# A change to a kernel

A Trainium2 kernel in Tile for eight cores. Each change is traced through the code before it is run; then its result is given, and at the end why.

## The inputs

From the reference program:

~~~python
D_MODEL = 1024
BATCH = 1
SEQ = 128
DEPTH = 2
DEC_BATCH = 1
DEC_SEQ = 512
PAST_LEN = 128
GRID_W = 64
HEAD_DIM = 64
N_HEADS = 8
N_KV_HEADS = 2
GROUP = N_HEADS // N_KV_HEADS
ATTN_W = N_HEADS * HEAD_DIM
KV_W = N_KV_HEADS * HEAD_DIM
WINDOW = 128
BLOCK = 128
HY_W = 512
FILT_EMB = 33
FILT_BANDS = (FILT_EMB - 1) // 2
FILT_HIDDEN = 64
D_FF = 2816
CONV_W = 3
ROPE_BASE = 10000.0
LN_EPS = 1e-5
DEEPNORM_ALPHA = (2 * DEPTH) ** 0.25
DEEPNORM_BETA = (8 * DEPTH) ** -0.25
IN_COLS = ATTN_W + 2 * KV_W + 3 * HY_W + 2 * D_MODEL
SPLITS = [ATTN_W, ATTN_W + KV_W, ATTN_W + 2 * KV_W, ATTN_W + 2 * KV_W + 3 * HY_W,
          ATTN_W + 2 * KV_W + 3 * HY_W + D_MODEL]
kernel_name = 'hybrid_dit_swa_hyena_deepnorm_step'
~~~

The reference program's inputs, by name, type and shape, before any split over the cores:

~~~text
x_prompt: bfloat16 [1, 128, 1024]
x_sample: bfloat16 [1, 512, 1024]
cache_k: bfloat16 [1, 2, 128, 2, 64]
cache_v: bfloat16 [1, 2, 128, 2, 64]
c: bfloat16 [1, 1024]
c_ctx: bfloat16 [1024]
w_ada: bfloat16 [2, 1024, 6144]
b_ada: bfloat16 [2, 6144]
w_in: bfloat16 [2, 1024, 4352]
attn_sink: bfloat16 [2, 8]
hy_conv_w: bfloat16 [2, 3, 1536]
hy_conv_b: bfloat16 [2, 1536]
filt_w1: bfloat16 [2, 33, 64]
filt_b1: bfloat16 [2, 64]
filt_freq1: bfloat16 [2, 64]
filt_w2: bfloat16 [2, 64, 64]
filt_b2: bfloat16 [2, 64]
filt_freq2: bfloat16 [2, 64]
filt_w3: bfloat16 [2, 64, 1024]
hy_bias: bfloat16 [2, 512]
w_pa: bfloat16 [2, 512, 1024]
w_pb: bfloat16 [2, 512, 1024]
w_out: bfloat16 [2, 1024, 1024]
ln1_g: bfloat16 [2, 1024]
ln1_b: bfloat16 [2, 1024]
w_up: bfloat16 [2, 1024, 5632]
ffn_conv_w: bfloat16 [2, 3, 2816]
ffn_conv_b: bfloat16 [2, 2816]
w_down: bfloat16 [2, 2816, 1024]
ln2_g: bfloat16 [2, 1024]
ln2_b: bfloat16 [2, 1024]
~~~

## The kernel

This version passes the check below. Parts that the changes do not touch are left out, as marked.

~~~python
import math
import numpy as np
import concourse.bass as bass
from concourse import mybir
BF = mybir.dt.bfloat16
F32 = mybir.dt.float32
I32 = mybir.dt.int32
AF = mybir.ActivationFunctionType
OP = mybir.AluOpType
AX = mybir.AxisListType
import ml_dtypes
BF_NP = ml_dtypes.bfloat16
# ... lines 13 to 17 left out
def input_shard_spec():
    a = ("core_a", "core_b", "hbm")
    return {
# ... lines 21 to 25 left out
        "hy_bias": (None, a),
        "w_pa": (None, None, a),
        "w_pb": (None, None, a),
# ... lines 29 to 36 stand in the diff
    }
def _tables():
    t = {}
    t["ident"] = np.eye(128).astype(BF_NP)
# ... lines 41 to 70 left out
    C, S = dft(512)
# ... lines 72 to 77 left out
    def feats(L):
# ... lines 79 to 83 left out
    tp, fp = feats(128)
# ... lines 85 to 87 left out
    win = np.zeros((8, 128, 5, 2, 64), np.float32)
# ... lines 89 to 101 left out
def segs(c0, c1):
    out = []
    if c0 < 128:
        out.append((c0, min(c1, 128), 1))
    if c1 > 128:
        out.append((max(c0, 128), c1, 0))
    return out
UCH = [(0, 384), (384, 640)]
DCH = [(0, 383), (383, 640)]
# ... lines 111 to 115 left out
def kernel(tc, ins, outs):
    nc = tc.nc
    tabs = {k: nc.inline_tensor(v, name="tab_" + k) for k, v in _tables().items()}
    pid = nc.partition_id()
    kvh = pid // 4
    mm_ = nc.tensor.matmul
    V = nc.vector
    S = nc.scalar
# ... lines 124 to 126 left out
    with es:
        P1 = es.enter_context(tc.sbuf_pool(name="p1", bufs=1))
        P2 = es.enter_context(tc.sbuf_pool(name="p2", bufs=2))
        PW = es.enter_context(tc.sbuf_pool(name="pw", bufs=1))
        PA = es.enter_context(tc.sbuf_pool(name="pa", bufs=2))
        PS = es.enter_context(tc.psum_pool(name="ps", bufs=1))
        def psum(tag, dt=F32, w=512):
            return PS.tile([128, w], dt, name="ps_" + tag, tag="ps", bufs=8)
        gate_on = [None]
        def dma(out, in_, eng=None):
            i = (eng or nc.sync).dma_start(out=out, in_=in_)
            if gate_on[0] is not None:
                tc.add_manual_dep(i.ins, gate_on[0].ins.name, SYNC, reason="throttle")
            return i
# ... lines 141 to 147 left out
        ident = P1.tile([128, 128], BF, name="ident")
# ... lines 149 to 160 left out
        def load_const(nm, shape, view, dt=BF):
            t = P1.tile(shape, dt, name="c_" + nm)
            dma(t[:], view)
            cst[nm] = t
            return t
# ... lines 166 to 172 left out
        hcw = ins["hy_conv_w"].rearrange("l j c -> j l c")
        hcb = ins["hy_conv_b"]
        sink = P1.tile([128, 2], BF, name="sink")
        hyb = P1.tile([1, 2, 64], BF, name="hyb")
        def vrow(r, n, w0, w1, src):
            t, o = (vb1, 0) if r < 8 else (vb2, 8)
            dma(t[2 * (r - o):2 * (r - o) + 2 * n, w0:w1], src, nc.gpsimd)
        def vectors_a():
            vrow(0, 3, 0, 64, hcw[:, :, bass.ds(pid * 64 + 512, 64)])
            vrow(0, 3, 64, 128, hcw[:, :, bass.ds(pid * 64, 64)])
            vrow(3, 1, 0, 64, hcb[:, bass.ds(pid * 64 + 512, 64)])
            vrow(3, 1, 64, 128, hcb[:, bass.ds(pid * 64, 64)])
            vrow(4, 3, 0, 64, hcw[:, :, bass.ds(pid * 64 + 1024, 64)])
            vrow(7, 1, 0, 64, hcb[:, bass.ds(pid * 64 + 1024, 64)])
            dma(sink[:], ins["attn_sink"].rearrange("l o -> o l").to_broadcast([128, 2]), nc.gpsimd)
            dma(hyb[:], ins["hy_bias"][:, :].unsqueeze(0), nc.gpsimd)
        def vectors_b():
# ... lines 190 to 197 stand in the diff
                vrow(17 + i, 1, 0, w, ins["ffn_conv_b"][:, i * 128:i * 128 + w])
        fw = []
        for l in range(2):
            w1b = P1.tile([33, 64], BF, name=f"w1b{l}")
# ... lines 202 to 210 stand in the diff
        win_src = [0] * 2
        def load_win_a(l):
            t = PW.tile([128, 8, 640], BF, name="win", tag="win")
            load_win_c(l, t, ((256, pid * 64 + 1792), (320, kvh * 64 + 640)))
            return t
        def load_win_c(l, t, cols):
            src = ins["w_in"][l].rearrange("(k p) n -> p k n", p=128)
            for o, off in cols:
                dma(t[:, :, o:o + 64], src[:, :, bass.ds(off, 64)])
        def load_win_r(l, t):
            load_win_c(l, t, ((128, pid * 64 + 1280), (192, pid * 64 + 768), (0, kvh * 64 + 512), (64, pid * 64)))
        def load_win_b(l, t):
            src = ins["w_in"][l].rearrange("(k p) n -> p k n", p=128)
            dma(t[:, :, 384:512], src[:, :, bass.ds(pid * 128 + 2304, 128)])
            dma(t[:, :, 512:640], src[:, :, bass.ds(pid * 128 + 3328, 128)])
        onesdf = P1.tile([128, 1], F32, name="onesdf")
        V.memset(onesdf[:], 1.0 / 1024)
        dmy = P1.tile([128, 1], F32, name="dmy")
        onesd = P1.tile([128, 1], BF, name="onesd")
        V.memset(onesd[:], 1.0 / 1024)
        tp = psum("sm", BF, 1024)
# ... lines 232 to 238 left out
        V.tensor_tensor(out=cT[:, 2:4, :], in0=cF[:], in1=cT[:, 0:2, :], op=OP.subtract)
        vt = P1.tile([128, 72], F32, name="vt")
        vta = P1.tile([128, 12], F32, name="vta")
        tp = psum("sm", BF, 1024)
# ... lines 243 to 245 left out
        def vec_filt():
            tp = psum("sm", BF, 1024)
            nc.tensor.transpose(tp[:, 0:8], vbf[:], ident[0:8, 0:8])
            V.tensor_copy(vtf[:], tp[:, 0:8])
        def vec_a():
            tp = psum("sm", BF, 1024)
# ... lines 252 to 255 left out
        def vec_b():
            tp = psum("sm", BF, 1024)
# ... lines 258 to 260 left out
        def vcol(r, l, p0=0, p1=128):
            return vt[p0:p1, 2 * r + l:2 * r + l + 1]
        modv = [P1.tile([128, 6, 2], F32, name=f"modv{l}") for l in range(2)]
        def ada_chunk(l, s):
# ... lines 265 to 268 left out
            add, mul = (1.0, None) if s in (1, 4) else (0.0, 0.5 if s == 2 else None)
# ... lines 270 to 289 left out
        def corr(l, which_ln, W, nc_):
            h = nc_ // 2
            cp = P1.tile([4, nc_], BF, name=f"crp{l}{which_ln}", tag="crp")
            cs = P1.tile([4, nc_], BF, name=f"crs{l}{which_ln}", tag="crs")
            E = eab[l, which_ln]
            for q in range(2):
                ps = psum("at")
                for k in range(8):
                    mm_(ps[0:40, :h], E[:, k, :], W[:, k, q * h:(q + 1) * h], start=k == 0, stop=k == 7)
                S.copy(cp[:, q * h:(q + 1) * h], ps[0:4, :h])
                V.tensor_copy(cs[:, q * h:(q + 1) * h], ps[32:36, :h])
            crt[l, which_ln] = (cs, cp)
        def corr_mm(ps, p, key, o, c0, c1):
            sg = segs(c0, c1)
            for i, (s0, s1, w) in enumerate(sg):
                mm_(ps[0:p, s0 - c0:s1 - c0], crt[key][w][:, o:o + p], lnr["rw"][c0][:, s0 - c0:s1 - c0], start=False, stop=True, skip_group_check=True)
        agb = P1.tile([128, 8], F32, name="agb")
        sinkf = P1.tile([128, 2], F32, name="sinkf")
        sinkp = P1.tile([128, 2], F32, name="sinkp")
        ax = P2.tile([128, 640], F32, name="ax", tag="ax")
        xp = psum("mm", BF, 1024)
        for i in range(5):
            nc.tensor.transpose(xp[:, i * 128:(i + 1) * 128], xt[:, i, :], ident[:])
# ... lines 313 to 322 stand in the diff
        hmod = S.mul(ax[:], xp[:, 0:640], ALPHA)
        def pair(nm, ch):
            return [P1.tile([128, 8, c1 - c0], BF, name=f"{nm}{i}") for i, (c0, c1) in enumerate(ch)]
        e1 = [pair("e1a", [(0, 384), (383, 640)]), pair("e1b", DCH)]
        e2, e3, e4 = pair("e2", UCH), pair("e3", UCH), pair("e4", UCH)
        e5 = pair("e5", DCH)
        est = [[P1.tile([128, 8, 10], F32, name=f"est{a}{b}") for b in range(2)] for a in range(2)]
# ... lines 330 to 332 left out
        def gather(dst, src, pattern="R p f -> S p R f", mode="repeat"):
            cc, sems = cc_box
            s = sems.pop(0)
            inc = cc.remote_dma_broadcast_einops(dst, src, remote_sem=s, **{mode: pattern})
            cc.wait_inc(s, inc, acquire=[dst])
# ... lines 338 to 342 left out
                nc.gpsimd.memset(z[:, p:p + 1], 0.0)
        vectors_a()
        GG = [None, None]
# ... lines 346 to 381 stand in the diff
            psA = psum("mm")
            psB = psum("mm")
            w3v = fw[l][2][:].rearrange("k d c -> k (d c)")
            for q in range(5):
                h, c = divmod(q * 128, 384)
                o = psB[:, c:c + 128] if h else psA[:, c:c + 128]
                mm_(o, h2[h * 64:(h + 1) * 64, c:c + 128], w3v[h * 64:(h + 1) * 64], start=True, stop=True)
            wv = cst["win"]
            V.tensor_tensor(out=hw[:, 0:3, :], in0=psA[:, 0:384].rearrange("p (a b) -> p a b", a=3), in1=wv[:, 0:3, :], op=OP.mult)
            V.tensor_tensor(out=hw[:, 3:5, :], in0=psB[:, 0:256].rearrange("p (a b) -> p a b", a=2), in1=wv[:, 3:5, :], op=OP.mult)
            for i in (0, 1):
                V.tensor_tensor(out=hw[0:1, i, 0:64], in0=hw[0:1, i, 0:64], in1=hyb[:, l, :], op=OP.add)
            hsd = P1.tile([128, 2, 5, 64], BF, name="fhsd", tag="fhsd")
            V.tensor_tensor(out=hsd[:, 0], in0=hw[:, :, 0:64], in1=hw[:, :, 64:128], op=OP.add)
            V.tensor_tensor(out=hsd[:, 1], in0=hw[:, :, 64:128], in1=hw[:, :, 0:64], op=OP.subtract)
            fst[l] = hsd
        def filt_dft(l):
            hsd = fst[l]
            ps = psum("mm")
            D = cst["dft"]
            for cs in range(2):
                for j in range(4):
                    o = cs * 256 + j * 64
                    for i in range(4):
                        mm_(ps[:, o:o + 64], D[:, cs, i, j * 128:(j + 1) * 128], hsd[:, cs, 1 + i, :], start=i == 0, stop=i == 3)
            g = P1.tile([128, 768], F32, name=f"GG{l}", tag="GG")
            S.copy(g[:, 0:512], ps[:])
            V.tensor_copy(g[:, 512:768], ps[:, 0:256])
            GG[l] = g
            ps = psum("mm")
            Dp = cst["dftp"]
            for cs in range(2):
                mm_(ps[:, cs * 64:cs * 64 + 64], Dp[:, cs, :], hsd[:, cs, 0, :], start=True, stop=True)
            g = P1.tile([128, 192], F32, name=f"GGp{l}", tag="GGp")
            V.tensor_copy(g[:, 0:128], ps[:, 0:128])
            V.tensor_copy(g[:, 128:192], ps[:, 0:64])
            GGp[l] = g
# ... lines 419 to 431 left out
        def load_pab(l):
            t = PW.tile([128, 8, 128], BF, name="wpab", tag="wpab")
            dma(t[0:64], ins["w_pa"][l].rearrange("(k p) n -> p k n", p=64))
            dma(t[64:128], ins["w_pb"][l].rearrange("(k p) n -> p k n", p=64))
            t2 = PW.tile([128, 8, 128], BF, name="wout", tag="wout")
            dma(t2[:], ins["w_out"][l].rearrange("(k p) n -> p k n", p=128))
            return t, t2
        def load_up(l):
            t = PW.tile([128, 8, 704], BF, name="wup", tag="wup")
            src = ins["w_up"][l].rearrange("(k p) n -> p k n", p=128)
            dma(t[:, :, 0:352], src[:, :, bass.ds(pid * 352, 352)])
            dma(t[:, :, 352:704], src[:, :, bass.ds(pid * 352 + 2816, 352)])
            return t
        def load_dn(l):
            t2 = PW.tile([128, 3, 1024], BF, name="wdn", tag="wdn")
# ... lines 447 to 469 stand in the diff
            w = P2.tile([128, 7, 5], F32, name="lw", tag="lw")
# ... lines 471 to 477 stand in the diff
            V.tensor_scalar(out=wi[:, 0:m], in0=ve.bitcast(I32), scalar1=1, scalar2=None, op0=OP.logical_shift_right)
            V.tensor_scalar(out=y0.bitcast(I32), in0=wi[:, 0:m], scalar1=-1.0, scalar2=float(0x5F3759DF), op0=OP.mult, op1=OP.add)
            V.tensor_tensor(out=q, in0=y0, in1=y0, op=OP.mult)
            V.tensor_scalar(out=ys, in0=y0, scalar1=0.375, scalar2=None, op0=OP.mult)
# ... lines 482 to 487 stand in the diff
            return sc
        def ln_rows(sc, ranges):
            c0 = ranges[0][0]
            tl = [t for r in ranges for t in lntiles(*r)]
            n = ranges[-1][1] - c0
            pt = psum("at", BF, 1024)
            for i, t in enumerate(tl):
                nc.tensor.transpose(pt[0:4, i * 128:(i + 1) * 128], sc[:, i, :], ident[:])
            rw = P2.tile([4, 640], BF, name="rw", tag="rw")
            m = len(tl)
            f = m if tl[-1] - c0 == (m - 1) * 128 else m - 1
            V.tensor_copy(rw[:, :f * 128], pt[0:4, :f * 128])
            if f < m:
                V.tensor_copy(rw[:, f * 128:n], pt[0:4, m * 128 - (n - f * 128):m * 128])
            return rw, c0, ranges
        def ln_rows2(t):
            rw, c0, ranges = t
            for r0, r1 in ranges:
                pr = psum("at")
                mm_(pr[:, :r1 - r0], cst["sel"][:, 0, :], rw[:, r0 - c0:r1 - c0], start=True, stop=True)
                S.copy(rbc[:, r0:r1], pr[:, :r1 - r0])
                lnr["rw"][r0] = rw[:, r0 - c0:r1 - c0]
        def ln_apply(yf, c0, c1, eng=None):
            n = c1 - c0
            pm = psum("at")
            mm_(pm[:, :n], cst["sel"][:, 1, :], lnr["rw"][c0], start=True, stop=True)
            t1 = P2.tile([128, 384], F32, name="t1", tag="t1", bufs=3)
            V.tensor_tensor(out=t1[:, :n], in0=yf[:, c0:c1], in1=pm[:, :n], op=OP.subtract)
            (eng or V).tensor_tensor(out=t1[:, :n], in0=t1[:, :n], in1=rbc[:, c0:c1], op=OP.mult)
            return t1
# ... lines 518 to 526 left out
        def ip_mm(l, ci, j, B):
            c0, c1 = DCH[ci]
            n = c1 - c0
            src = e1[l][ci]
            W = win_t[l]
            ps = psum("mm")
            for k in range(8):
                i = mm_(ps[:, :n], W[:, k, j * 128:(j + 1) * 128], src[:, k, 0:n], start=k == 0, stop=k == 7)
                marks.setdefault(("in", l), i)
                if j == 3:
                    marks.setdefault(("gate", l), i)
            ipp[ci, j] = ps
        def ip_ev(l, ci, j, B):
# ... lines 540 to 586 left out
        def ip(l, ci, j, B):
            ip_mm(l, ci, j, B)
            ip_ev(l, ci, j, B)
# ... lines 590 to 618 left out
            V.scalar_tensor_tensor(out=B["uv"][0:64, c0:c1], in0=p2[0:64, :n], scalar=vcol(7, l, 0, 64), in1=B["xx"][0:64, c0:c1],
                                   op0=OP.add, op1=OP.mult)
        def uv_trans(l, B, b0, b1):
            tp = psum("at", BF, 1024)
            m = b1 - b0
            for i in range(m):
                nc.tensor.transpose(tp[:, i * 128:(i + 1) * 128], B["uv"][:, (b0 + i) * 128:(b0 + i + 1) * 128], ident[:])
# ... lines 626 to 638 left out
        def hy_prod(l, B, sample):
# ... lines 640 to 647 left out
            yf = P1.tile([128, 2, wd], BF, name="yf", tag=f"yf{nf}")
# ... lines 649 to 651 left out
        def hy_idft_mm(l, B, sample):
            nf = 4 if sample else 1
            n = 512 if sample else 128
            yf = hst[sample]
# ... lines 656 to 666 left out
        def att_scores(l, B, bs):
            ckT, cv = layer_w[l]["ctx"]
            st = []
# ... lines 670 to 735 left out
        def kv_prep(l, B):
            tp = psum("sm", BF, 1024)
            nc.tensor.transpose(tp[:, 0:64], B["kq"][0:64, 0:128], ident[0:64, 0:64])
            kvt = P2.tile([128, 128], BF, name="kvt", tag="kvt")
            V.tensor_copy(kvt[:, 0:64], tp[:, 0:64])
            V.tensor_copy(kvt[:, 64:128], B["uvT"][:, 0, 64:128])
            B["kvt"] = kvt
        def kv_out(l, B):
            gather(ekv[:], B["kvt"][:])
            for r in (0, 4):
                nc.sync.dma_start(out=outs[2][0, l, :, r // 4, :], in_=ekv[:, r, 0:64])
                nc.sync.dma_start(out=outs[3][0, l, :, r // 4, :], in_=ekv[:, r, 64:128])
        def proj(l, B, ci):
            c0, c1 = UCH[ci]
            n = c1 - c0
            wpab, wout = layer_w[l]["pab"]
            pa = psum("mm")
            pb = psum("mm")
            for r in range(8):
                marks["proj", l, ci] = mm_(pa[:, :n], wpab[0:64, r, :], e2[ci][0:64, r, :], start=r == 0, stop=r == 7)
                mm_(pb[:, :n], wpab[64:128, r, :], e2[ci][64:128, r, :], start=r == 0, stop=r == 7)
            ta = P2.tile([128, 384], F32, name="ma", tag="t1", bufs=3)
            tb = P2.tile([128, 512], F32, name="mb", tag="t2", bufs=1)
            V.scalar_tensor_tensor(out=ta[:, :n], in0=B["g"][:, 0, c0:c1], scalar=1.0, in1=pa[:, :n], op0=OP.add, op1=OP.mult)
            V.scalar_tensor_tensor(out=tb[:, :n], in0=B["g"][:, 1, c0:c1], scalar=1.0, in1=pb[:, :n], op0=OP.add, op1=OP.mult)
            V.tensor_tensor(out=B["mg"][:, c0:c1], in0=ta[:, :n], in1=tb[:, :n], op=OP.add)
            gather(e3[ci][:], B["mg"][:, c0:c1])
        def out_mm(l, B, ci):
            c0, c1 = UCH[ci]
            n = c1 - c0
            wpab, wout = layer_w[l]["pab"]
            po = psum("mm")
            for r in range(8):
                mm_(po[:, :n], wout[:, r, :], e3[ci][:, r, :], start=r == 0, stop=r == 7)
# ... lines 770 to 785 stand in the diff
            n = c1 - c0
            wup, wdn = layer_w[l]["up"], layer_w[l].get("dn")
            p = 128 if i < 2 else 96
            for w in which:
                ps = psum("mm")
                for k in range(8):
                    x = mm_(ps[0:p, :n], wup[:, k, w * 352 + i * 128:w * 352 + i * 128 + p], e4[ci][:, k, :], start=k == 0, stop=k == 7)
# ... lines 793 to 795 left out
        def up_e1(l, B, ci, i):
            c0, c1 = UCH[ci]
            d0, d1 = DCH[ci]
# ... lines 799 to 809 left out
        def up_e2(l, B, ci, i):
# ... lines 811 to 814 left out
            for s0, s1, w in segs(d0, d1):
                a = zc(s0)
                m = s1 - s0
                for r in range(3):
                    mm_(pc[0:p, s0 - d0:s1 - d0], t[0:p, 3 * i + r, 0:p], zg[i][0:p, a + r - 1:a + r - 1 + m], start=r == 0, stop=r == 2)
            ge = P2.tile([128, 384], BF, name="ge", tag="ge")
            S.activation(ge[0:p, :d1 - d0], pc[0:p, :d1 - d0], AF.Gelu, bias=vcol(17 + i, l, 0, p))
            cvs[ci, i] = ge
        def up_e3(l, B, ci, i):
            d0, d1 = DCH[ci]
            p = 128 if i < 2 else 96
            V.tensor_tensor(out=B["u2"][0:p, i, d0:d1], in0=cvs[ci, i][0:p, :d1 - d0], in1=B["val"][i][0:p, d0:d1], op=OP.mult)
        def down(l, B, ci, ds=range(8)):
            c0, c1 = DCH[ci]
            n = c1 - c0
            wup, wdn = layer_w[l]["up"], layer_w[l].get("dn")
            for d in ds:
                ps = psum("at")
# ... lines 833 to 839 stand in the diff
            if ds[-1] == 7:
                gather(e5[ci][:], B["pt"][:, :, c0:c1], "R p S f -> S p R f", "rearrange")
        def post_mm(l, B, ci):
            c0, c1 = DCH[ci]
            n = c1 - c0
            ps = psum("mm")
            for r in range(8):
                mm_(ps[:, :n], ident[:], e5[ci][:, r, :], start=r == 0, stop=r == 7)
            for s0, s1, w in segs(c0, c1):
                V.scalar_tensor_tensor(out=B["ax2"][:, s0:s1], in0=ps[:, s0 - c0:s1 - c0], scalar=modv[l][:, 5, w:w + 1],
                                       in1=B["ax2"][:, s0:s1], op0=OP.mult, op1=OP.add)
# ... lines 851 to 882 stand in the diff
            B["q"] = P1.tile([64, 640], BF, name="q", tag="q")
            B["k"] = P1.tile([64, 640], BF, name="k", tag="k")
            B["uv"] = P1.tile([128, 640], BF, name="uv", tag="uv")
            B["uvT"] = P1.tile([128, 5, 128], BF, name="uvT", tag="uvT")
            B["xx"] = P1.tile([128, 640], BF, name="xx", tag="xx")
# ... lines 888 to 890 left out
            B["fo"] = P1.tile([128, 640], BF, name="fo", tag="kq")
            B["h2"] = P2.tile([128, 640], BF, name="h2", tag="h")
            B["hn"] = P2.tile([128, 640], BF, name="hn", tag="h")
# ... lines 894 to 899 stand in the diff
                B["axn"] = P2.tile([128, 640], F32, name="axn", tag="ax")
            return B
        def warm(n):
            ps = psum("at")
# ... lines 904 to 910 stand in the diff
                    ip_mm(l, a[0], a[1], B)
                    gate.append(a)
                    break
            def g_ev():
                while gate:
                    a = gate.pop(0)
                    ip_ev(l, a[0], a[1], B)
# ... lines 918 to 921 left out
            hy_prod(l, B, False)
            dp = att_norm(sp, mp)
# ... lines 924 to 958 stand in the diff
            corr(l, 1, layer_w[l]["up"], 704)
            run("e")
# ... lines 961 to 967 stand in the diff
            sc = ln_chain(5, est[0][0])
            table(AF.Gelu)
            up_mm(l, B, 0, 0)
            run("c")
            rw = ln_rows(sc, UCH)
            up_mm(l, B, 0, 1, (0,))
            ln_rows2(rw)
            run("k")
# ... lines 976 to 986 left out
            run("m")
# ... lines 988 to 991 left out
            up_e2(l, B, 1, 0)
            up_e1(l, B, 1, 1)
# ... lines 994 to 999 stand in the diff
            up_e1(l, B, 1, 2)
            up_e3(l, B, 1, 1)
            up_e2(l, B, 1, 2)
# ... lines 1003 to 1012 stand in the diff
            cc_box[0] = cc
            cc_box[1] = list(cc.sems)
# ... lines 1015 to 1020 stand in the diff
            load_const("cos", [128, 512], tabs["cos"][:, :])
            load_const("sin", [128, 512], tabs["sin"][:, :])
            load_const("dft", [128, 2, 4, 512], tabs["dft"][:, :, :, :])
            ctx0 = load_ctx(0)
            load_const("dftp", [128, 4, 128], tabs["dftp"][:, :, :])
            load_const("mask", [128, 256], tabs["mask"][:, :])
            load_ada(0, 3)
            load_ada(0, 4)
            load_const("idft", [128, 2, 4, 512], tabs["idft"][:, :, :, :])
            load_win_b(0, win_t[0])
# ... lines 1031 to 1048 stand in the diff
            filt_w3(0)
            table(AF.Exp)
            ip_mm(0, 0, 0, B0)
            ip_mm(0, 1, 0, B0)
            uv_trans(0, B0, 0, 5)
            layer_w[0] = {"ctx": ctx_fin(0, ctx0), "pab": pab0, "up": up0}
            ip_ev(0, 0, 0, B0)
            ip_ev(0, 1, 0, B0)
            sp0 = att_scores(0, B0, [-1])
            filt_dft(0)
            def f0c():
                vec_b()
                ada_chunk(0, 3)
                ada_chunk(0, 4)
                affine(0, 1, 0, 4, 3)
# ... lines 1064 to 1074 stand in the diff
                load_ada(0, 5)
                load_ada(1, 1)
                layer_w[0]["dn"] = load_dn(0)
                load_ada(1, 0)
                win_t[1] = load_win_a(1)
                load_win_r(1, win_t[1])
                load_win_b(1, win_t[1])
                box.append(load_ctx(1))
# ... lines 1083 to 1110 stand in the diff
            ip_ev(1, 0, 0, B1)
            layer_w[1] = {"ctx": ctx_fin(1, ctx1)}
            loads_after(marks["chain"])
# ... lines 1114 to 1121 left out
            ip(1, 0, 3, B1)
            def f1e():
                ada_chunk(1, 2)
                ada_chunk(1, 5)
        with tc.collective(replica_groups=ALL, sems=24,
                           shared_outs=[t[:] for t in e1[0] + e2 + e3 + e4 + e5 + [ekv]] + [t[:] for a in est for t in a]) as cc:
# ... lines 1128 to 1135 stand in the diff
            ip_mm(1, 1, 0, B1)
            ln_rows2(rw)
            ip_ev(1, 1, 2, B1)
            ip_ev(1, 1, 1, B1)
            uv_trans(1, B1, 0, 2)
            sp1 = att_scores(1, B1, [-1])
            conv(1, B1, 382, 640)
            ip_ev(1, 1, 0, B1)
# ... lines 1144 to 1157 stand in the diff
~~~

## The check

Each version is built for the chip and then run in the instruction-level simulator with its race detector on. The run must end, and the outputs must be finite and agree with the reference within bounds. A version can fail by a data race, a semaphore race, a deadlock, NaN or inf, wrong values, a read of memory that it has not written, or a refusal by the build. The simulator fills memory that was never written with NaN and refuses most reads of bytes that still belong to an earlier tile. Tile gives a tile its slot at its first write; tiles of one tag take their slots in the order in which the code first writes them, while other ready work may be reordered; a deadlock over slots is found when the kernel is built.

## Change 1, to the kernel above

~~~diff
--- before.py
+++ after.py
@@ -29,8 +29,6 @@
         "w_out": (None, None, a),
         "ln1_g": (None, a),
         "ln1_b": (None, a),
-        "ln2_g": (None, a),
-        "ln2_b": (None, a),
         "ffn_conv_w": (None, None, a),
         "ffn_conv_b": (None, a),
         "w_down": (None, a, None),
@@ -190,8 +188,8 @@
             fcw = ins["ffn_conv_w"].rearrange("l j c -> j l c")
             vrow(20, 1, 0, 128, ins["ln1_g"][:, :])
             vrow(21, 1, 0, 128, ins["ln1_b"][:, :])
-            vrow(22, 1, 0, 128, ins["ln2_g"][:, :])
-            vrow(23, 1, 0, 128, ins["ln2_b"][:, :])
+            vrow(22, 1, 0, 128, ins["ln2_g"][:, bass.ds(pid * 128, 128)])
+            vrow(23, 1, 0, 128, ins["ln2_b"][:, bass.ds(pid * 128, 128)])
             for i in range(3):
                 w = 128 if i < 2 else 96
                 vrow(8 + 3 * i, 3, 0, w, fcw[:, :, i * 128:i * 128 + w])
@@ -202,9 +200,10 @@
             w2b = P1.tile([128, 64], BF, name=f"w2b{l}")
             w3 = P1.tile([128, 2, 64], BF, name=f"w3{l}")
             fw.append((w1b, w2b, w3))
+        def load_f1(l):
+            dma(fw[l][0][:], ins["filt_w1"][l])
         def load_filt(l):
             w1b, w2b, w3 = fw[l]
-            dma(w1b[:], ins["filt_w1"][l])
             for h in (0, 64):
                 dma(w2b[h:h + 64], ins["filt_w2"][l])
                 dma(w3[h:h + 64], ins["filt_w3"][l].rearrange("k (d c) -> k d c", d=2)[:, :, bass.ds(pid * 64, 64)])
@@ -313,10 +312,11 @@
         ada_chunk(0, 1)
         ada_chunk(0, 0)
         h_sb = P2.tile([128, 640], BF, name="h", tag="h")
+        load_const("feats", [33, 768], tabs["feats"][:, :], F32)
+        load_f1(0)
+        load_f1(1)
         win_t = [load_win_a(0), None]
-        load_win_c(0, win_t[0], ((128, pid * 64 + 1280), (192, pid * 64 + 768)))
-        load_const("feats", [33, 768], tabs["feats"][:, :], F32)
-        load_filt(0)
+        load_win_c(0, win_t[0], ((128, pid * 64 + 1280),))
         for c0, c1, w in segs(0, 383) + segs(383, 640):
             V.tensor_scalar(out=h_sb[:, c0:c1], in0=xp[:, c0:c1], scalar1=modv[0][:, 1, w:w + 1],
                             scalar2=modv[0][:, 0, w:w + 1], op0=OP.mult, op1=OP.add)
@@ -346,36 +346,42 @@
         GGp = [None, None]
         fst = {}
         def filt_prep(l):
-            w1b, w2b, w3 = fw[l]
-            w1f = P1.tile([33, 64], F32, name=f"w1f{l}", tag="w1f")
-            V.tensor_copy(w1f[:], w1b[:])
-            w2f = P1.tile([128, 64], F32, name=f"w2f{l}", tag="w2f")
-            V.tensor_copy(w2f[:], w2b[:])
-            fq = P1.tile([128, 4], F32, name=f"fq{l}", tag="fq")
+            w1f = P1.tile([33, 64], F32, name=f"w1f{l}")
+            V.tensor_copy(w1f[:], fw[l][0][:])
+            fq = P1.tile([128, 4], F32, name=f"fq{l}")
             for a in range(2):
                 V.tensor_scalar(out=fq[:, 2 * a:2 * a + 1], in0=vtf[:, 2 + 4 * a + l:3 + 4 * a + l], scalar1=1.0 / (2 * math.pi),
                                 scalar2=None, op0=OP.mult)
                 V.tensor_tensor(out=fq[:, 2 * a + 1:2 * a + 2], in0=fq[:, 2 * a:2 * a + 1], in1=vtf[:, 4 * a + l:4 * a + l + 1],
                                 op=OP.mult)
-            fst[l] = (w1f, w2f, fq)
+            fst[l] = [w1f, None, fq, fh0t[:, l, :], None]
+        def filt_prep2(l):
+            w2f = P1.tile([128, 64], F32, name=f"w2f{l}")
+            V.tensor_copy(w2f[:], fw[l][1][:])
+            fst[l][1] = w2f
+        fh0t = P1.tile([128, 2, 384], F32, name="fh0", tag="u2")
         def filt_mlp(l, a):
-            w1f, w2f, fq = fst[l][0:3]
+            w1f, w2f, fq, h0, _ = fst[l]
             M = 1.5 * 2.0 ** 23
             ps = psum("mm")
             for h in range(2):
                 if a == 0:
                     mm_(ps[h * 64:(h + 1) * 64, 0:384], w1f[:], cst["feats"][:, h * 384:(h + 1) * 384], start=True, stop=True)
                 else:
-                    mm_(ps[h * 64:(h + 1) * 64, 0:384], w2f[h * 64:(h + 1) * 64, :], fst[l][3][h * 64:(h + 1) * 64, :], start=True, stop=True)
+                    mm_(ps[h * 64:(h + 1) * 64, 0:384], w2f[h * 64:(h + 1) * 64, :], h0[h * 64:(h + 1) * 64, :], start=True, stop=True)
             u = P2.tile([128, 384], F32, name="fu", tag="t1", bufs=3)
             V.tensor_scalar(out=u[:, :384], in0=ps[:, :384], scalar1=fq[:, 2 * a:2 * a + 1],
                             scalar2=fq[:, 2 * a + 1:2 * a + 2], op0=OP.mult, op1=OP.add)
             rn = P2.tile([128, 512], F32, name="frn", tag="t2", bufs=1)
             V.tensor_scalar(out=rn[:, :384], in0=u[:, :384], scalar1=M, scalar2=None, op0=OP.add)
             V.scalar_tensor_tensor(out=u[:, :384], in0=rn[:, :384], scalar=-M, in1=u[:, :384], op0=OP.add, op1=OP.subtract)
-            h = P1.tile([128, 384], F32 if a == 0 else BF, name=f"fh{a}", tag="u2" if a == 0 else "fh1")
-            S.activation(h[:], u[:, :384], AF.Sin, scale=-2 * math.pi)
-            fst[l] = fst[l] + (h,)
+            if a == 0:
+                h = h0
+            else:
+                ht = P1.tile([128, 384], BF, name="fh1", tag="fh1") if l == 0 else P2.tile([128, 384], BF, name="fh1", tag="sq")
+                h = ht[:]
+                fst[l][4] = ht
+            S.activation(h, u[:, :384], AF.Sin, scale=-2 * math.pi)
         def filt_w3(l):
             h2 = fst[l][4]
             hw = P1.tile([128, 5, 128], F32, name="fhw", tag="pt")
@@ -447,23 +453,27 @@
             dma(t2[:, 0:2, :], ins["w_down"][l][0:256].rearrange("(k p) n -> p k n", p=128))
             dma(t2[0:96, 2, :], ins["w_down"][l][256:352])
             return t2
-        def ln_sq(yf, c0, c1):
+        def ln_sq(yf, c0, c1, yb, dve):
             sq = P2.tile([128, 384], BF, name="sq", tag="sq")
             S.activation(sq[:, :c1 - c0], yf[:, c0:c1], AF.Square)
+            if dve:
+                V.tensor_copy(yb[:, c0:c1], yf[:, c0:c1])
+            else:
+                S.copy(yb[:, c0:c1], yf[:, c0:c1])
             return sq
         def ln_stats(yf, parts, eslot):
             ps = psum("at")
             tl = [(t, sq, c0) for sq, c0, c1 in parts for t in lntiles(c0, c1)]
             m = len(tl)
             for i, (t, sq, c0) in enumerate(tl):
-                mm_(ps[:, i:i + 1], yf[:, t:t + 128], onesdf[:], start=True, stop=True)
+                mm_(ps[:, i:i + 1], yf[:, t:t + 128], onesd[:], start=True, stop=True)
             for i, (t, sq, c0) in enumerate(tl):
                 mm_(ps[:, m + i:m + i + 1], sq[:, t - c0:t - c0 + 128], onesd[:], start=True, stop=True)
             st = P2.tile([128, 10], F32, name="st", tag="st")
             S.copy(st[:, 0:2 * m], ps[:, 0:2 * m])
             gather(eslot[:, :, 0:2 * m], st[:, 0:2 * m])
         lnr = {"rw": {}}
-        def ln_chain(m, eslot):
+        def ln_chain(m, eslot, rows=True):
             sm = P2.tile([128, 10], F32, name="lsm", tag="lsm")
             marks["chain"] = V.tensor_reduce(out=sm[:, 0:2 * m], in_=eslot[:, :, 0:2 * m].rearrange("p r f -> p f r"), axis=AX.X, op=OP.add)
             mu = sm[:, 0:m]
@@ -471,7 +481,8 @@
             sqm, ve, w1, y0, r, q, ys = (w[:, a, 0:m] for a in range(7))
             sc = P2.tile([128, 5, 4], BF, name="lsc", tag="lsc")
             V.scalar_tensor_tensor(out=sqm, in0=mu, scalar=-1.0, in1=mu, op0=OP.mult, op1=OP.mult)
-            V.tensor_copy(sc[:, 0:m, 0], mu)
+            if rows:
+                V.tensor_copy(sc[:, 0:m, 0], mu)
             V.tensor_tensor(out=ve, in0=sqm, in1=sm[:, m:2 * m], op=OP.add)
             V.tensor_scalar(out=ve, in0=ve, scalar1=0.0, scalar2=EPS, op0=OP.max, op1=OP.add)
             wi = P2.tile([128, 5], I32, name="lwi", tag="lwi")
@@ -482,6 +493,9 @@
             V.tensor_tensor(out=w1, in0=q, in1=ve, op=OP.mult)
             V.scalar_tensor_tensor(out=q, in0=w1, scalar=-10.0 / 3.0, in1=w1, op0=OP.add, op1=OP.mult)
             V.scalar_tensor_tensor(out=r, in0=q, scalar=5.0, in1=ys, op0=OP.add, op1=OP.mult)
+            if not rows:
+                V.scalar_tensor_tensor(out=w[:, 5, 0:m], in0=mu, scalar=-1.0, in1=r, op0=OP.mult, op1=OP.mult)
+                return w
             V.tensor_copy(sc[:, 0:m, 2], r)
             V.tensor_tensor(out=sc[:, 0:m, 1], in0=ve, in1=r, op=OP.mult)
             V.tensor_tensor(out=sc[:, 0:m, 3], in0=r, in1=sc[:, 0:m, 2], op=OP.subtract)
@@ -770,16 +784,18 @@
             for s0, s1, w in segs(c0, c1):
                 V.scalar_tensor_tensor(out=B["ax"][:, s0:s1], in0=po[:, s0 - c0:s1 - c0], scalar=modv[l][:, 2, w:w + 1],
                                        in1=B["ax"][:, s0:s1], op0=OP.mult, op1=OP.add)
-            return ln_sq(B["ax"], c0, c1), c0, c1
+            return ln_sq(B["ax"], c0, c1, B["yb"], ci == 1), c0, c1
         def out_send(l, B, ci):
             c0, c1 = UCH[ci]
             scale_a(B["ax"], c0, c1, ab[l, 1], B["h2"])
             gather(e4[ci][:], B["h2"][:, c0:c1])
         def out_fin(l, B, ci):
             c0, c1 = UCH[ci]
-            n = c1 - c0
-            t1 = ln_apply(B["ax"], c0, c1, nc.gpsimd)
-            S.activation(B["ax2"][:, c0:c1], t1[:, :n], AF.Identity, scale=agb[:, 0 + l:1 + l], bias=agb[:, 2 + l:3 + l])
+            finq[ci] = ln_apply(B["ax"], c0, c1, nc.gpsimd)
+        def out_fin2(l, B, ci):
+            c0, c1 = UCH[ci]
+            S.activation(B["ax2"][:, c0:c1], finq[ci][:, :c1 - c0], AF.Identity, scale=agb[:, 0 + l:1 + l], bias=agb[:, 2 + l:3 + l])
+        finq = {}
         upp = {}
         def up_mm(l, B, ci, i, which=(0, 1)):
             c0, c1 = UCH[ci]
@@ -833,7 +849,7 @@
                 for i in range(3):
                     p = 128 if i < 2 else 96
                     mm_(ps[:, :n], wdn[0:p, i, d * 128:(d + 1) * 128], B["u2"][0:p, i, c0:c1], start=i == 0, stop=i == 2)
-                if d % 2:
+                if d % 2 and not (ci == 1 and d > 4):
                     V.tensor_copy(B["pt"][:, d, c0:c1], ps[:, :n])
                 else:
                     S.copy(B["pt"][:, d, c0:c1], ps[:, :n])
@@ -851,32 +867,64 @@
             if l == 0:
                 scale_a(B["ax2"], c0, c1, ab[l, 2], B["hn"])
                 gather(e1[1][ci][:], B["hn"][:, c0:c1])
-            postq[ci] = ln_sq(B["ax2"], c0, c1), c0, c1
+            postq[ci] = ln_sq(B["ax2"], c0, c1, B["yb2"], True), c0, c1
         postq = {}
         def post_st(l, B, ci):
-            ln_stats(B["ax2"], [postq[ci]], est[1][ci])
-        def post_fin(l, B, ci, last):
+            ln_stats(B["yb2"], [postq[ci]], est[1][ci])
+        def post_fin(l, B, ci):
             c0, c1 = DCH[ci]
             n = c1 - c0
             t1 = ln_apply(B["ax2"], c0, c1)
-            if not last:
-                S.activation(B["axn"][:, c0:c1], t1[:, :n], AF.Identity, scale=agb[:, 4 + l:5 + l], bias=agb[:, 6 + l:7 + l])
-            else:
-                o = B["fo"]
-                V.tensor_scalar(out=o[:, c0:c1], in0=t1[:, :n], scalar1=vcol(22, l), scalar2=vcol(23, l), op0=OP.mult, op1=OP.add)
-                i0 = (c0 + 127) // 128 if ci == 0 else DCH[0][1] // 128
-                i1 = c1 // 128
-                m = i1 - i0
-                tp = psum("mm", BF, 1024)
-                for i in range(m):
-                    nc.tensor.transpose(tp[:, i * 128:(i + 1) * 128], o[:, (i0 + i) * 128:(i0 + i + 1) * 128], ident[:])
-                ot = P2.tile([128, 4, 128], BF, name="ot", tag="ot", bufs=1)
-                V.tensor_copy(ot[:, 0:m, :], tp[:, :m * 128].rearrange("p (a b) -> p a b", b=128))
-                eo = e1[0][1 - ci][:].rearrange("p a b -> p (a b)")[:, 0:m * 1024].rearrange("p (i r d) -> p i r d", r=8, d=128)
-                gather(eo, ot[:, 0:m, :], "R p i d -> S p i R d")
-                for q in range(i0, i1):
-                    dst = outs[0][0] if q == 0 else outs[1][0, (q - 1) * 128:q * 128, :]
-                    nc.sync.dma_start(out=dst, in_=eo[:, q - i0].rearrange("p r d -> p (r d)"))
+            S.activation(B["axn"][:, c0:c1], t1[:, :n], AF.Identity, scale=agb[:, 4 + l:5 + l], bias=agb[:, 6 + l:7 + l])
+        FT = [(0, 1), (2, 3, 4)]
+        fin = {}
+        def fin_load():
+            t = PW.tile([128, 5, 1024], BF, name="fin", tag="win")
+            dma(t[:, 0, :], ins["ln2_g"][1:2, :].to_broadcast([128, 1024]))
+            dma(t[:, 1, :], ins["ln2_b"][1:2, :].to_broadcast([128, 1024]))
+            fin["t"] = t
+            fin["yb"] = P1.tile([128, 640], BF, name="fyb", tag="uv")
+            fin["sq"] = P1.tile([128, 640], BF, name="fsq", tag="xx")
+            fin["eo"] = [e1[0][1 - ci][:].rearrange("p a b -> p (a b)")[:, 0:len(FT[ci]) * 1024].rearrange("p (i r d) -> p i r d", r=8, d=128)
+                         for ci in range(2)]
+        def fin_mm(B, ci):
+            c0, c1 = DCH[ci]
+            n = c1 - c0
+            ps = psum("mm")
+            for r in range(8):
+                mm_(ps[:, :n], ident[:], e5[ci][:, r, :], start=r == 0, stop=r == 7)
+            for s0, s1, w in segs(c0, c1):
+                V.scalar_tensor_tensor(out=fin["yb"][:, s0:s1], in0=ps[:, s0 - c0:s1 - c0], scalar=modv[1][:, 5, w:w + 1],
+                                       in1=B["ax2"][:, s0:s1], op0=OP.mult, op1=OP.add)
+            S.activation(fin["sq"][:, c0:c1], fin["yb"][:, c0:c1], AF.Square)
+            m = len(FT[ci])
+            tp = psum("mm", BF, 1024)
+            for i, q in enumerate(FT[ci]):
+                nc.tensor.transpose(tp[:, i * 128:(i + 1) * 128], fin["yb"][:, q * 128:(q + 1) * 128], ident[:])
+            ot = P2.tile([128, 4, 128], BF, name="ot", tag="ot", bufs=1)
+            V.tensor_copy(ot[:, 0:m, :], tp[:, :m * 128].rearrange("p (a b) -> p a b", b=128))
+            fin["ot"] = ot
+        def fin_send(ci):
+            gather(fin["eo"][ci], fin["ot"][:, 0:len(FT[ci]), :], "R p i d -> S p i R d")
+        def fin_stats(ci):
+            m = len(FT[ci])
+            ps = psum("at")
+            for i, q in enumerate(FT[ci]):
+                mm_(ps[:, i:i + 1], fin["yb"][:, q * 128:(q + 1) * 128], onesd[:], start=True, stop=True)
+                mm_(ps[:, m + i:m + i + 1], fin["sq"][:, q * 128:(q + 1) * 128], onesd[:], start=True, stop=True)
+            st = P2.tile([128, 10], F32, name="st", tag="st")
+            S.copy(st[:, 0:2 * m], ps[:, 0:2 * m])
+            gather(est[1][ci][:, :, 0:2 * m], st[:, 0:2 * m])
+        def fin_apply(ci, sc):
+            t = fin["t"]
+            for i, q in enumerate(FT[ci]):
+                o = t[:, 2 + (q % 3), :]
+                y = fin["eo"][ci][:, i].rearrange("p r d -> p (r d)")
+                S.activation(o, y, AF.Identity, scale=sc[:, 4, i:i + 1], bias=sc[:, 5, i:i + 1])
+                V.tensor_tensor(out=o, in0=o, in1=t[:, 0, :], op=OP.mult)
+                V.tensor_tensor(out=o, in0=o, in1=t[:, 1, :], op=OP.add)
+                dst = outs[0][0] if q == 0 else outs[1][0, (q - 1) * 128:q * 128, :]
+                nc.sync.dma_start(out=dst, in_=o)
         def bufs_for(l, ax_t):
             B = {}
             B["kq"] = P1.tile([128, 640], BF, name="kq", tag="kq")
@@ -894,6 +942,8 @@
             B["u2"] = P1.tile([128, 3, 640], BF, name="u2", tag="u2")
             B["val"] = [P1.tile([128, 640], BF, name=f"val{i}", tag=f"val{i}") for i in range(3)]
             B["pt"] = P1.tile([128, 8, 640], BF, name="pt", tag="pt")
+            B["yb"] = P1.tile([128, 640], BF, name="yb", tag="uv")
+            B["yb2"] = P1.tile([128, 640], BF, name="yb2", tag="xx")
             B["ax"] = ax_t
             B["ax2"] = P2.tile([128, 640], F32, name="ax2", tag="ax")
             if l == 0:
@@ -904,7 +954,7 @@
             for i in range(n):
                 mm_(ps[:], ident[:], cst["dft"][:, 0, 0, :], start=True, stop=True)
         def front3(l, B, h, sp):
-            gi = iter([(0, 3), (0, 4)] if l == 0 else [])
+            gi = iter([(0, 3), (0, 4), (1, 3)] if l == 0 else [(1, 3), (1, 4)])
             gate = []
             def g_mm():
                 for a in gi:
@@ -924,35 +974,37 @@
             hy_prod(l, B, True)
             s23 = att_scores(l, B, [2, 3])
             pp = att_pt(sp, dp)
-            g_mm()
+            if l == 0:
+                g_mm()
             m01 = att_soft(l, s01)
             att_po(l, B, sp, pp)
             hy_idft_mm(l, B, False)
             hy_idft_mm(l, B, True)
             m23 = att_soft(l, s23)
             g_ev()
+            g_mm()
             d01 = att_norm(s01, m01)
             p01 = att_pt(s01, d01)
             hy_out(l, B, False)
             hy_out(l, B, True)
-            g_mm()
             att_po(l, B, s01, p01)
             gather(e2[0][:], B["ah"][:, 0:384])
             d23 = att_norm(s23, m23)
             p23 = att_pt(s23, d23)
-            ip_mm(l, 1, 3, B)
+            g_ev()
+            g_mm()
             att_po(l, B, s23, p23)
             gather(e2[1][:], B["ah"][:, 384:640])
             g_ev()
-            ip_ev(l, 1, 3, B)
             if "c" in h:
                 h["c"]()
-            ip(l, 1, 4, B)
             ffn_diags(l)
         def back(l, B, h):
             run = lambda k: h[k]() if k in h else None
             run("o")
             proj(l, B, 0)
+            if l == 0:
+                ip(l, 1, 4, B)
             proj(l, B, 1)
             run("p")
             kv_prep(l, B)
@@ -961,7 +1013,7 @@
             q0 = out_mm(l, B, 0)
             out_send(l, B, 0)
             q1 = out_mm(l, B, 1)
-            ln_stats(B["ax"], [q0, q1], est[0][0])
+            ln_stats(B["yb"], [q0, q1], est[0][0])
             out_send(l, B, 1)
             run("a")
             warm(4)
@@ -994,6 +1046,8 @@
             out_fin(l, B, 0)
             out_fin(l, B, 1)
             down(l, B, 0)
+            out_fin2(l, B, 0)
+            out_fin2(l, B, 1)
             up_e3(l, B, 1, 0)
             up_mm(l, B, 1, 2)
             up_e2(l, B, 1, 1)
@@ -1003,10 +1057,18 @@
             up_e3(l, B, 1, 2)
             table(AF.Exp)
             kv_out(l, B)
-            post_mm(l, B, 0)
+            run("n")
+            if l == 0:
+                post_mm(l, B, 0)
+            else:
+                fin_mm(B, 0)
+                fin_send(0)
             run("d")
             down(l, B, 1, range(4))
-            post_st(l, B, 0)
+            if l == 0:
+                post_st(l, B, 0)
+            else:
+                fin_stats(0)
             down(l, B, 1, range(4, 8))
         with tc.collective(replica_groups=ALL, sems=24,
                            shared_outs=[t[:] for t in e1[0] + e1[1] + e2 + e3 + e4 + e5 + [ekv]] + [t[:] for a in est for t in a] + [t[:] for t in eab.values()]) as cc:
@@ -1015,6 +1077,9 @@
             for ci, (c0, c1) in enumerate(DCH):
                 gather(e1[0][ci][:, :, 0:c1 - c0], h_sb[:, c0:c1])
             loads_after(hmod)
+            load_win_c(0, win_t[0], ((192, pid * 64 + 768),))
+            load_filt(0)
+            load_filt(1)
             load_win_c(0, win_t[0], ((0, kvh * 64 + 512), (64, pid * 64)))
             load_const("win", [128, 5, 128], tabs["win"][bass.ds(pid * 128, 128), :].rearrange("p (a b) -> p a b", b=128), F32)
             load_const("rot", [128, 128], tabs["rot"][:, :])
@@ -1031,18 +1096,22 @@
             load_const("sel", [4, 2, 128], tabs["sel"][:, :, :])
             pab0 = load_pab(0)
             up0 = load_up(0)
-            load_filt(1)
             vec_filt()
+            filt_prep(0)
+            filt_prep(1)
+            filt_mlp(0, 0)
+            filt_mlp(1, 0)
             vec_a()
-            filt_prep(0)
             B0 = bufs_for(0, ax)
             conv_diags(0)
             vectors_b()
+            filt_prep2(0)
+            filt_prep2(1)
             ip(0, 0, 2, B0)
-            filt_mlp(0, 0)
             ip(0, 0, 1, B0)
+            filt_mlp(0, 1)
             ip(0, 1, 2, B0)
-            filt_mlp(0, 1)
+            filt_mlp(1, 1)
             ip(0, 1, 1, B0)
             conv(0, B0, 0, 382)
             conv(0, B0, 382, 640)
@@ -1064,11 +1133,10 @@
             def f0p():
                 loads_after(marks["proj", 0, 0])
                 load_ada(0, 2)
-                filt_mlp(1, 0)
+                filt_w3(1)
             def f0e():
+                filt_dft(1)
                 ada_chunk(0, 2)
-            def f0b():
-                filt_mlp(1, 1)
             front3(0, B0, {"c": f0c}, sp0)
             def f0k():
                 loads_after(marks["up", 0])
@@ -1083,28 +1151,26 @@
                 load_ada(1, 3)
                 load_ada(1, 4)
             def f0a():
-                filt_w3(1)
                 ada_chunk(0, 5)
             def f0m():
                 ada_chunk(1, 1)
                 ada_chunk(1, 0)
                 affine(0, 2, 1, 1, 0)
             def f0l():
-                filt_dft(1)
                 conv_diags(1)
             box = []
-            back(0, B0, {"o": lambda: filt_prep(1), "p": f0p, "e": f0e, "k": f0a, "m": f0m, "a": f0b, "c": f0k, "d": f0l})
+            back(0, B0, {"p": f0p, "e": f0e, "k": f0a, "m": f0m, "c": f0k, "d": f0l, "n": lambda: corr(0, 2, win_t[1], 640)})
             ctx1 = box[0]
             B1 = bufs_for(1, B0["axn"])
             sc = ln_chain(3, est[1][0])
-            corr(0, 2, win_t[1], 640)
+            ip_mm(1, 0, 2, B1)
             post_mm(0, B0, 1)
             rw = ln_rows(sc, DCH[0:1])
-            ip_mm(1, 0, 2, B1)
+            ip_mm(1, 0, 1, B1)
             post_st(0, B0, 1)
             ln_rows2(rw)
             ip_ev(1, 0, 2, B1)
-            ip(1, 0, 1, B1)
+            ip_ev(1, 0, 1, B1)
             scB = ln_chain(3, est[1][1])
             ip_mm(1, 0, 0, B1)
             conv(1, B1, 0, 382)
@@ -1128,8 +1194,8 @@
             cc_box[0] = cc
             cc_box[1] = list(cc.sems)
             def g1a():
-                post_fin(0, B0, 0, False)
-                post_fin(0, B0, 1, False)
+                post_fin(0, B0, 0)
+                post_fin(0, B0, 1)
             ip_mm(1, 1, 2, B1)
             ip_mm(1, 1, 1, B1)
             rw = ln_rows(scB, DCH[1:2])
@@ -1144,14 +1210,12 @@
             ip(1, 0, 4, B1)
             uv_trans(1, B1, 2, 5)
             front3(1, B1, {}, sp1)
-            back(1, B1, {"e": f1e, "p": g1a})
-            sc = ln_chain(3, est[1][0])
-            post_mm(1, B1, 1)
-            rw = ln_rows(sc, DCH[0:1])
-            ln_rows2(rw)
-            post_st(1, B1, 1)
-            post_fin(1, B1, 0, True)
-            sc = ln_chain(3, est[1][1])
-            rw = ln_rows(sc, DCH[1:2])
-            ln_rows2(rw)
-            post_fin(1, B1, 1, True)
+            back(1, B1, {"e": f1e, "p": g1a, "c": fin_load})
+            scA = ln_chain(2, est[1][0], rows=False)
+            warm(6)
+            fin_mm(B1, 1)
+            fin_stats(1)
+            fin_send(1)
+            fin_apply(0, scA)
+            scB = ln_chain(3, est[1][1], rows=False)
+            fin_apply(1, scB)
~~~

### Trace

1. Hunks in order.
- `ln2_g`, `ln2_b` leave the shard spec; `vrow(22/23)` slice by `pid*128`.
- `load_f1` is split from `load_filt`; the feats and `win` loads move.
- Filter: `w1f`, `w2f`, `fq` per layer; `fh0t` [128,2,384] F32 on tag `u2`; layer 1's `fh1` on tag `sq`.
- `ln_sq` also writes a bf16 copy (`yb` on tag `uv`, `yb2` on `xx`); statistics use `onesd`.
- `ln_chain(rows=False)` returns `w`.
- `out_fin` is split around `down(0)`; `down` changes its copy engine for ci 1, d 5 and 7.
- The last LayerNorm becomes `fin_*`, with a `fin` tile on tag `win`.
- `front3` has a new gate order; for layer 0, `ip(l, 1, 4)` moves into `back`, between `proj(0)` and `proj(1)`.
- `corr(0, 2, ...)` moves to hook "n"; the filter calls of layer 1 move earlier.

2. Sharding. Does `ds(pid * 128, 128)` fit? Without a spec entry the input is the full [2,1024]; core 7 reads 896:1024. `fin_load` broadcasts a [1,1024] row to [128,1024], like the `sink` load. The input list gives `ln2_g` and `ln2_b` as bfloat16 and the `fin` tile is `BF`, so these loads on the `nc.sync` queue need no cast.

3. Filter order. `fh0t` takes 2·384·4 = 3072 B; `B["u2"]` on the same tag takes 3·640·2 = 3840 B. First writes run `filt_mlp(0,0)`, `(1,0)`, then `hp1` in the two `hy_prod` calls of `front3`, then layer 0's `up_e3`. The last readers, `filt_mlp(0,1)` and `(1,1)`, come before `front3`, so the slot is free by then. `fst[l][1]` is filled by `filt_prep2` before `filt_mlp(l,1)`; `fst[l][4]` is filled before `filt_w3(l)`. Layer 1's `fh1` on `sq` is read last in `filt_w3(1)` (hook "p"), ahead of `ln_sq` in `out_mm`. `w1f`, `w2f` and `fq` grow by 256+256+16 = 528 B.

4. Tags `uv` and `xx`. `uv` first writes go uv0, yb0 (`out_mm`), uv1 (layer 1's `ip_ev`/`conv`), yb1, fyb. yb0's last reader is `ln_stats`, earlier than any layer 1 evacuation. For `xx`, yb2 is read by `post_st(0, B0, 1)`, which stands before `ip_ev(1, 0, 2, B1)`. Layer 1's `yb2` is never written and so takes no slot. Each tile is finished with before its successor.

5. Tail. `FT[0]` needs tokens 0..255 and `fin_mm(B,0)` writes 0..382; `FT[1]` needs 256..639 and both halves exist by then. `eo` for ci 0 is `e1[0][1]`: 8·257 = 2056 elements for 2048; for ci 1 it is 8·384 = 3072 for 3072. In `w`, index 4 is `r`, and index 5 (`q`, already consumed) takes -mu·r, so the Identity activation gives (y-mu)·r. `fin` is 5·1024·2 = 10240 B, equal to `win`'s 8·640·2. Its write at hook "c" follows layer 1's last `ip_mm`, (1,4) in `front3`. Row 2 serves q = 0 and q = 3; the second write follows the first's DMA through Tile's tracking. Fourteen gathers use the second collective's 24 semaphores, as before.

6. `corr` at "n": `eab[0,2]` comes from `affine(0, 2, ...)` at "m", and `win_t[1]` from "c". Both hooks run earlier. The `crp`/`crs` slot of `(0,1)` has its last use in the `up` steps, all before "n".

7. PSUM. Each gate's `ip_mm` is followed by `g_ev` before the next `g_mm` in the code. The attention steps are left out, so the exact peak of the 8 slots cannot be formed. At the transition, `ip_mm(1,0,2)` and `(1,0,1)` hold two banks beside a few short-lived ones.

8. Gate order, run by hand for layer 0. `gi` is (0,3), (0,4), (1,3), and three `g_mm` calls take all three. `ip(0, 1, 4)` now runs after `proj(l, B, 0)`. Does `proj(0)` need anything of it?
- `w_in` columns for j=3 come from 2304 and for j=4 from 3328, the two gates; `proj` reads them as `B["g"][:, 0, ...]` and `B["g"][:, 1, ...]`.
- `ip_mm` splits by `DCH = [(0, 383), (383, 640)]`: for ci 0, n = 383, and `ps[:, :n]` has columns 0..382 only. Column 383 belongs to ci 1.
- `proj` splits by `UCH = [(0, 384), (384, 640)]`: for ci 0 its `tb` line reads `in0=B["g"][:, 1, c0:c1]`, columns 0..383.

So `proj(0, B, 0)` reads `g[:, 1, 383]`, whose only source is `ip(0, 1, 4)`, now on the following line. Plane 0 is covered, since (1,3) is evacuated by the last `g_ev()` in `front3`.

9. Could something else fill that column? `ip_ev`'s body is left out, but for (0,4) its input is a PSUM tile whose matmuls wrote 383 columns, from `src[:, k, 0:n]`. The value of token 383's second gate does not exist before the ci 1 matmul. Tile orders a read after earlier writes in the code; it does not move a later write ahead of the read. In layer 0 this is the first `g` tile of the run, and of the columns read, 128 partitions of one column remain unwritten in it: NaN fill.

10. Layer 1 is different: `gi` is (1,3), (1,4), both evacuated in `front3`, so `proj(1, B, 0)` sees column 383 written. The previous order had `ip(l, 1, 4)` at the end of `front3` for both layers.

11. Weighing: the read in step 8 is certain on every schedule, because it is fixed by code order, and it comes early in layer 0's `back`. Nothing found before it fails. The forecast is that the simulator should meet an unwritten read at `proj`'s `tb` line; a NaN carried on into `mg` and `e3` would be the consequence of the same fault.

Verdict before the run: it reads memory that it has not written, or goes out of bounds (chance of passing: 6 in 100).

### Result

The version read memory that it had not written, or went out of bounds.

~~~text
concourse.bass_interp.WorkerFailure: Worker process crashed during simulation: 2 (exit code 1), 3 (exit code 1), 4 (exit code 1), 5 (exit code 1), 6 (exit code 1), 7 (exit code 1), 8 (exit code 1)
Worker 2 raised RuntimeError: Attempt to read data for sbuf tensor g_366 (id: 99) accessed memory that's partially uninitialized
(The other workers' errors are in this exception's `raised`, and on stderr.)
~~~

## Trying a fix

Steps 8 and 9 already found this fault. The message's `g_366` fits `B["g"]`, and "partially uninitialized" fits the one missing column of the read, 383 of plane 1. The error is worker 2's; the other workers' texts are not shown. The repair puts `ip(l, 1, 4, B)` ahead of `proj(l, B, 0)`.

~~~diff
--- before.py
+++ after.py
@@ -1003,7 +1003,7 @@
             run = lambda k: h[k]() if k in h else None
             run("o")
-            proj(l, B, 0)
             if l == 0:
                 ip(l, 1, 4, B)
+            proj(l, B, 0)
             proj(l, B, 1)
             run("p")
~~~

Both DCH halves of plane 1 are now written in the code before `proj` reads columns 0 to 383, and layer 1 already had that order. No tile, byte or semaphore is added; the `mm` bank of `ip` is released before `proj` takes its pair. `win_t[0]` is still read before hook "c". The remaining risk is a fault in the later, unreached tail: the `fin` tile, the reused tags `uv` and `xx`, or values. Steps 3 to 6 found none there. Chance of passing: 83 in 100.

The patched version passed the check.

The run confirms that, with `ip(l, 1, 4, B)` written first, the check passes; the patched version was not run on a chip. The patch cures the fault and gives up only the gate step's place between the two `proj` calls. The end of `front3` would serve too. The try's "bank of `ip` is released before `proj` takes its pair" is not assured: with `tag="ps", bufs=8`, `proj` may take other slots while that bank is held.

## Why change 1 failed

The rule is code order: Tile makes a read wait for writes that stand earlier in the code and does not bring a later write forward. A chunk of `UCH` that ends at 384 therefore needs both chunks of `DCH`, which meet at 383, evacuated above it. Before the change, `ip(l, 1, 4, B)` near the end of `front3` saw to that for both layers, ahead of all of `back`.

A chip would be harmed too (not run): the code itself makes it multiply stale bytes into column 383 of `mg`, which `gather(e3[ci][:], B["mg"][:, c0:c1])` sends to every core.

The trace in hindsight. The forecast was right, and step 8 decided it. Recounted: 3072, 3840, 528, 2056 and 10240 hold, as do 14 gathers in the second collective. Step 9 leaned on the left-out body of `ip_ev`, and step 8's column-to-plane link is inferred from `ip_mm` and `proj`. The message comes from the simulation, so the build had already accepted step 2's DMA and found no slot deadlock from step 7's PSUM use. The patched version keeps step 2's loads, changes the PSUM use only in that the bank of `ip(0, 1, 4)` is first written ahead of `proj(0)`'s pair, and passes; so step 7's doubt does not stand against it in the simulator, though the exact peak is still not known.

To carry over. When a change moves a producer past a consumer and the two split the token range differently (383 against 384 here), check the boundary column: each chunk's read range must be covered by writes that come earlier in the code.
